# Short-convolution path: first tap and the compression-MLP PSUM copy moved from VectorE to ScalarE, with a new conv scratch layout in p_h

A Trainium2 kernel in raw Bass, reviewed for correctness before it was run.

## The reference

~~~python
import jax, jax.numpy as jnp
from jax import lax
import numpy as np
D_MODEL = 2048
BATCH = 1
SEQ = 256
DEPTH = 1
D_FF = 5632
CONV_WIDTH = 1024
CONV_K = 3
N_HEADS = 16
N_KV = 4
GROUP = N_HEADS // N_KV
HEAD_DIM = 64
ATTN_WIDTH = N_HEADS * HEAD_DIM
MIX_WIDTH = CONV_WIDTH + ATTN_WIDTH
KV_WIDTH = N_KV * HEAD_DIM
CMP_BLOCK = 32
CMP_STRIDE = 16
CMP_HIDDEN = 256
SLC_BLOCK = 64
SLC_TOPK = 16
N_LOCAL = 2
WINDOW = 512
Q_BLOCK = 128
N_GATES = 3
ROPE_THETA = 10000.0
EPS = 1e-6
NEG = -1e30
FORCE = 1e9
IN_WIDTH = 3 * CONV_WIDTH + ATTN_WIDTH + 6 * KV_WIDTH + N_GATES * N_HEADS
kernel_name = "hybrid_conv_nsa_macaron"
def rmsnorm(x, g):
    xf = x.astype(jnp.float32)
    y = xf * lax.rsqrt(jnp.mean(xf * xf, axis=-1, keepdims=True) + EPS)
    return (y * g.astype(jnp.float32)).astype(x.dtype)
def swiglu(h, wg, wu, wd):
    return (jax.nn.silu(h @ wg) * (h @ wu)) @ wd
def rope_tables(s):
    pos = jnp.arange(s, dtype=jnp.float32)
    inv = ROPE_THETA ** (-jnp.arange(0, HEAD_DIM, 2, dtype=jnp.float32) / HEAD_DIM)
    ang = pos[:, None] * inv[None, :]
    return jnp.cos(ang), jnp.sin(ang)
def apply_rope(x, cos, sin):
    x1, x2 = jnp.split(x, 2, axis=-1)
    c = cos[None, :, None, :]
    s = sin[None, :, None, :]
    return jnp.concatenate([x1 * c - x2 * s, x2 * c + x1 * s], axis=-1).astype(x.dtype)
def masked_softmax(s, mask):
    s = jnp.where(mask, s.astype(jnp.float32), NEG)
    return jax.nn.softmax(s, axis=-1) * mask
def short_conv_mixer(h, b_gate, c_gate, conv_w):
    u = c_gate * h
    y = lax.conv_general_dilated(
        u, conv_w[:, None, :].astype(u.dtype), window_strides=(1,),
        padding=[(CONV_K - 1, 0)], dimension_numbers=("NWC", "WIO", "NWC"),
        feature_group_count=CONV_WIDTH)
    return b_gate * y
def compress(tok, w1, w2, pe):
    s = tok.shape[1]
    n_cmp = (s - CMP_BLOCK) // CMP_STRIDE + 1
    idx = jnp.arange(n_cmp)[:, None] * CMP_STRIDE + jnp.arange(CMP_BLOCK)[None, :]
    blocks = tok[:, idx] + pe[None, None, :, None, :]
    hid = jax.nn.gelu(jnp.einsum('bnlhd,ldf->bnhf', blocks, w1))
    return jnp.einsum('bnhf,fd->bnhd', hid, w2)
def nsa_attention(q, kc, vc, ks, vs, kw, vw, gates):
    bsz, s = q.shape[0], q.shape[1]
    n_cmp = kc.shape[1]
    n_slc = s // SLC_BLOCK
    top_k = min(SLC_TOPK, n_slc)
    n_qb = s // Q_BLOCK
    q = (q * (HEAD_DIM ** -0.5)).reshape(bsz, s, N_KV, GROUP, HEAD_DIM)
    gates = gates.reshape(bsz, s, N_KV, GROUP, N_GATES)
    cmp_start = jnp.arange(n_cmp) * CMP_STRIDE
    cmp_end = cmp_start + CMP_BLOCK - 1
    slc_start = jnp.arange(n_slc) * SLC_BLOCK
    overlap = jnp.clip(jnp.minimum(cmp_start[:, None] + CMP_BLOCK, slc_start[None, :] + SLC_BLOCK)
                       - jnp.maximum(cmp_start[:, None], slc_start[None, :]), 0, None)
    overlap = overlap.astype(jnp.float32) / CMP_BLOCK
    ks_blk = ks.reshape(bsz, n_slc, SLC_BLOCK, N_KV, HEAD_DIM).transpose(0, 3, 1, 2, 4)
    vs_blk = vs.reshape(bsz, n_slc, SLC_BLOCK, N_KV, HEAD_DIM).transpose(0, 3, 1, 2, 4)
    kw_pad = jnp.pad(kw, ((0, 0), (WINDOW, 0), (0, 0), (0, 0)))
    vw_pad = jnp.pad(vw, ((0, 0), (WINDOW, 0), (0, 0), (0, 0)))
    bi = jnp.arange(bsz)[:, None, None, None]
    hi = jnp.arange(N_KV)[None, None, :, None]
    jblk = jnp.arange(n_slc)
    def block(c):
        s0 = c * Q_BLOCK
        qc = lax.dynamic_slice_in_dim(q, s0, Q_BLOCK, axis=1)
        gc = lax.dynamic_slice_in_dim(gates, s0, Q_BLOCK, axis=1)
        t = s0 + jnp.arange(Q_BLOCK)
        sc = jnp.einsum('bqhgd,bnhd->bqhgn', qc, kc)
        mc = (cmp_end[None, :] <= t[:, None])[None, :, None, None, :]
        pc = masked_softmax(sc, mc)
        o_cmp = jnp.einsum('bqhgn,bnhd->bqhgd', pc.astype(vc.dtype), vc)
        imp = jnp.einsum('bqhgn,nj->bqhj', pc, overlap)
        tb = t // SLC_BLOCK
        forced = (jblk[None, :] == 0) | ((jblk[None, :] <= tb[:, None])
                                         & (jblk[None, :] > tb[:, None] - N_LOCAL))
        valid = slc_start[None, :] <= t[:, None]
        imp = jnp.where(forced[None, :, None, :], FORCE, imp)
        imp = jnp.where(valid[None, :, None, :], imp, NEG)
        top_val, top_idx = lax.top_k(imp, top_k)
        sel_ok = top_val > 0.5 * NEG
        k_sel = ks_blk[bi, hi, top_idx]
        v_sel = vs_blk[bi, hi, top_idx]
        k_sel = k_sel.reshape(bsz, Q_BLOCK, N_KV, top_k * SLC_BLOCK, HEAD_DIM)
        v_sel = v_sel.reshape(bsz, Q_BLOCK, N_KV, top_k * SLC_BLOCK, HEAD_DIM)
        pos = top_idx[..., None] * SLC_BLOCK + jnp.arange(SLC_BLOCK)
        ms = sel_ok[..., None] & (pos <= t[None, :, None, None, None])
        ms = ms.reshape(bsz, Q_BLOCK, N_KV, 1, top_k * SLC_BLOCK)
        ss = jnp.einsum('bqhgd,bqhmd->bqhgm', qc, k_sel)
        ps = masked_softmax(ss, ms)
        o_slc = jnp.einsum('bqhgm,bqhmd->bqhgd', ps.astype(v_sel.dtype), v_sel)
        kwc = lax.dynamic_slice_in_dim(kw_pad, s0, Q_BLOCK + WINDOW, axis=1)
        vwc = lax.dynamic_slice_in_dim(vw_pad, s0, Q_BLOCK + WINDOW, axis=1)
        p = s0 - WINDOW + jnp.arange(Q_BLOCK + WINDOW)
        dist = t[:, None] - p[None, :]
        mw = ((dist >= 0) & (dist < WINDOW) & (p >= 0)[None, :])[None, :, None, None, :]
        sw = jnp.einsum('bqhgd,bkhd->bqhgk', qc, kwc)
        pw = masked_softmax(sw, mw)
        o_win = jnp.einsum('bqhgk,bkhd->bqhgd', pw.astype(vwc.dtype), vwc)
        o = gc[..., 0:1] * o_cmp + gc[..., 1:2] * o_slc + gc[..., 2:3] * o_win
        return o.reshape(bsz, Q_BLOCK, ATTN_WIDTH)
    out = lax.map(block, jnp.arange(n_qb))
    return out.transpose(1, 0, 2, 3).reshape(bsz, s, ATTN_WIDTH)
def hybrid_mixer(h, w_in, conv_w, cmp_k_w1, cmp_k_w2, cmp_k_pe, cmp_v_w1, cmp_v_w2,
                 cmp_v_pe, conv_out_norm, attn_out_norm, w_out, cos, sin):
    bsz, s, _ = h.shape
    proj = h @ w_in
    sizes = [CONV_WIDTH, CONV_WIDTH, CONV_WIDTH, ATTN_WIDTH] + [KV_WIDTH] * 6
    cuts = list(np.cumsum(sizes))
    (c_h, c_b, c_c, q, k_c, v_c, k_s, v_s, k_w, v_w, g) = jnp.split(proj, cuts, axis=-1)
    y_conv = short_conv_mixer(c_h, c_b, c_c, conv_w)
    hd = lambda a, n: a.reshape(bsz, s, n, HEAD_DIM)
    q = apply_rope(hd(q, N_HEADS), cos, sin)
    k_c = apply_rope(hd(k_c, N_KV), cos, sin)
    k_s = apply_rope(hd(k_s, N_KV), cos, sin)
    k_w = apply_rope(hd(k_w, N_KV), cos, sin)
    kc = compress(k_c, cmp_k_w1, cmp_k_w2, cmp_k_pe)
    vc = compress(hd(v_c, N_KV), cmp_v_w1, cmp_v_w2, cmp_v_pe)
    gates = jax.nn.sigmoid(g).reshape(bsz, s, N_HEADS, N_GATES)
    y_attn = nsa_attention(q, kc, vc, k_s, hd(v_s, N_KV), k_w, hd(v_w, N_KV), gates)
    y = jnp.concatenate([rmsnorm(y_conv, conv_out_norm), rmsnorm(y_attn, attn_out_norm)], axis=-1)
    return y @ w_out
def setup_inputs(seed: int = 0) -> dict:
    key = jax.random.key(seed)
    ks = jax.random.split(key, 24)
    f32 = jnp.float32
    nrm = lambda k, shape, scale: (jax.random.normal(k, shape, f32) * scale)
    gain = lambda k, n: 1.0 + 0.02 * jax.random.normal(k, (DEPTH, n), f32)
    L = DEPTH
    return {
        "x": jax.random.normal(ks[0], (BATCH, SEQ, D_MODEL), f32),
        "ffn1_norm": gain(ks[1], D_MODEL),
        "ffn1_wg": nrm(ks[2], (L, D_MODEL, D_FF), D_MODEL ** -0.5),
        "ffn1_wu": nrm(ks[3], (L, D_MODEL, D_FF), D_MODEL ** -0.5),
        "ffn1_wd": nrm(ks[4], (L, D_FF, D_MODEL), D_FF ** -0.5),
        "mix_norm": gain(ks[5], D_MODEL),
        "w_in": nrm(ks[6], (L, D_MODEL, IN_WIDTH), D_MODEL ** -0.5),
        "conv_w": nrm(ks[7], (L, CONV_K, CONV_WIDTH), CONV_K ** -0.5),
        "cmp_k_w1": nrm(ks[8], (L, CMP_BLOCK, HEAD_DIM, CMP_HIDDEN), (CMP_BLOCK * HEAD_DIM) ** -0.5),
        "cmp_k_w2": nrm(ks[9], (L, CMP_HIDDEN, HEAD_DIM), CMP_HIDDEN ** -0.5),
        "cmp_k_pe": nrm(ks[10], (L, CMP_BLOCK, HEAD_DIM), 0.1),
        "cmp_v_w1": nrm(ks[11], (L, CMP_BLOCK, HEAD_DIM, CMP_HIDDEN), (CMP_BLOCK * HEAD_DIM) ** -0.5),
        "cmp_v_w2": nrm(ks[12], (L, CMP_HIDDEN, HEAD_DIM), CMP_HIDDEN ** -0.5),
        "cmp_v_pe": nrm(ks[13], (L, CMP_BLOCK, HEAD_DIM), 0.1),
        "conv_out_norm": gain(ks[14], CONV_WIDTH),
        "attn_out_norm": gain(ks[15], ATTN_WIDTH),
        "w_out": nrm(ks[16], (L, MIX_WIDTH, D_MODEL), MIX_WIDTH ** -0.5),
        "ffn2_norm": gain(ks[17], D_MODEL),
        "ffn2_wg": nrm(ks[18], (L, D_MODEL, D_FF), D_MODEL ** -0.5),
        "ffn2_wu": nrm(ks[19], (L, D_MODEL, D_FF), D_MODEL ** -0.5),
        "ffn2_wd": nrm(ks[20], (L, D_FF, D_MODEL), D_FF ** -0.5),
        "final_norm": 1.0 + 0.02 * jax.random.normal(ks[21], (D_MODEL,), f32),
    }
def reference(x, ffn1_norm, ffn1_wg, ffn1_wu, ffn1_wd, mix_norm, w_in, conv_w,
              cmp_k_w1, cmp_k_w2, cmp_k_pe, cmp_v_w1, cmp_v_w2, cmp_v_pe,
              conv_out_norm, attn_out_norm, w_out, ffn2_norm, ffn2_wg, ffn2_wu,
              ffn2_wd, final_norm):
    cos, sin = rope_tables(x.shape[1])
    for i in range(DEPTH):
        x = x + 0.5 * swiglu(rmsnorm(x, ffn1_norm[i]), ffn1_wg[i], ffn1_wu[i], ffn1_wd[i])
        x = x + hybrid_mixer(rmsnorm(x, mix_norm[i]), w_in[i], conv_w[i],
                             cmp_k_w1[i], cmp_k_w2[i], cmp_k_pe[i],
                             cmp_v_w1[i], cmp_v_w2[i], cmp_v_pe[i],
                             conv_out_norm[i], attn_out_norm[i], w_out[i], cos, sin)
        x = x + 0.5 * swiglu(rmsnorm(x, ffn2_norm[i]), ffn2_wg[i], ffn2_wu[i], ffn2_wd[i])
    return rmsnorm(x, final_norm)
_drawn_inputs = setup_inputs
def setup_inputs(seed=0):
    import zlib
    import numpy as np
    out = dict(_drawn_inputs(seed))
    spreads = {}
    factors = {'ffn1_norm': 5.03,
     'cmp_k_pe': 5.458,
     'conv_out_norm': 5.827,
     'attn_out_norm': 5.85,
     'ffn2_norm': 8.0,
     'final_norm': 2.747}
    for name, (base, spread) in spreads.items():
        noise = np.random.default_rng([zlib.crc32(name.encode()), seed]).standard_normal(out[name].shape)
        drawn = base * np.exp(spread * noise) if base else spread * noise
        out[name] = __import__('jax').numpy.asarray(drawn.astype(out[name].dtype))
    for name, factor in factors.items():
        out[name] = (out[name] * factor).astype(out[name].dtype)
    return out
~~~

## The kernel before

This version passed the check below.

Parts that the change does not touch are left out, as marked.

~~~python
import concourse.bass as bass
from concourse import mybir
from contextlib import ExitStack
F32 = mybir.dt.float32
F32R = mybir.dt.float32r
BF16 = mybir.dt.bfloat16
ALU = mybir.AluOpType
ACT = mybir.ActivationFunctionType
AX = mybir.AxisListType
P = 128
TOK = 256
NT = TOK // P
DM = 2048
FF = 5632
CH = 512
KD = DM // P
KF = FF // P
NFC = FF // CH
NDC = DM // CH
GK = 2
SLOTS = 4
CONV = 1024
CT = CONV // P
HEADS, KV, GRP, HD = 16, 4, 4, 64
CMP_BLOCK, CMP_STRIDE, CMP_HID = 32, 16, 256
NCMP = (TOK - CMP_BLOCK) // CMP_STRIDE + 1
NCP = 16
EPS = 1e-6
BIG = 1e30
JD = KD // GK
JF = KF // GK
JH = CT // GK
FFN_GROUPS = 2 * NFC * JD + NDC * JF
MIX0 = FFN_GROUPS
N_IN = 11
IN_COL = [3072, 3584, 4608, 5120, 4096, 2560, 512, 1536, 0, 1024, 2048]
# ... lines 37 to 47 left out
MIX_ORDER = mixer_order()
AT = {key: MIX0 + n for n, key in enumerate(MIX_ORDER)}
FFN0 = [0, MIX0 + len(MIX_ORDER)]
END = FFN0[1] + FFN_GROUPS
OUT0 = AT[("out", 0), 0]
TICK0 = AT[("in", CC_UP), 1]
def started(jb):
    return AT[("in", jb), 0]
def done(*job):
    return max(c for (jb, _), c in AT.items() if jb == job) + 1
GATE_COL = 5632
NG = 3 * HEADS
CONV_K_ORDER = [2, 3, 0, 1]
V_FFN1, V_MIX, V_FFN2, V_CONVW, V_GC, V_GA, V_PEK, V_PEV, NVEC = 0, 16, 32, 48, 72, 80, 88, 104, 120
C_ID, C_CAUSAL, C_CMASK, C_BMASK, C_VALID, C_COS, C_SIN, C_ONE = 0, 128, 256, 288, 292, 294, 422, 550
NCONST = 551
# ... lines 64 to 91 left out
def build_program(nc, a, out):
    USE, EXTRA, seen = mixer_banks()
    GU_USE = [NDC, seen[4] + NDC]
    XT_USE = {0: 0, 1: NDC + NFC, 2: seen[4]}
# ... lines 96 to 175 left out
    at[0] = y_at
    ycT_hi = sb("ycT_hi", [P, CT, TOK], F32R)
    y_att = p_q
    blk_f = p_b[:, :, :].rearrange("p t (k m) -> p (t k) m", m=P)
    kvd = p_h[:, :, :].rearrange("p t (v j d) -> p t v j d", v=2, j=KV)
    kT2 = uT[:, :, 0:TOK].rearrange("p (v j) t -> p v j t", v=2)
    at[0] = qk_at
    aT_hi = sb("aT_hi", [P, CT, TOK], F32R)
    aT_lo = sb("aT_lo", [P, CT, TOK], F32R)
    at[0] = blk_at
    w_gate = sb("w_gate", [P, KD, NG])
    wg_hi = sb("wg_hi", [P, KD, NG], F32R)
    wg_lo = sb("wg_lo", [P, KD, NG], F32R)
    gT = sb("gT", [P, TOK])
    at[0] = blk_at
    hidkT = sb("hidkT", [P, 2, KV * NCP])
    hidvT = sb("hidvT", [P, 2, KV, GRP, NCP])
    kcT = sb("kcT", [P, 2, 2, NCP])
    vcb = sb("vcb", [P, 2, GRP, HD])
    pc = sb("pc", [P, NT, HEADS, NCP])
    pcT = sb("pcT", [P, NT, 2, P])
    assert at[0] <= qk_at
    at[0] = top
    ident = consts[:, C_ID:C_ID + P]
    cos_t = consts[:, C_COS:C_COS + NT * HD].rearrange("p (t d) -> p t d", t=NT)
    sin_t = consts[:, C_SIN:C_SIN + NT * HD].rearrange("p (t d) -> p t d", t=NT)
    ones = consts[:, C_ONE:C_ONE + 1]
    def cv(c, n=1):
        lo = (c // 4) * CH + (c % 2) * TOK
        return p_h[:, (c % 4) // 2, lo:lo + n * TOK]
    ctx = ExitStack()
    with ctx:
        ps = ctx.enter_context(nc.psum_tensor("ps", [P, 8, CH], F32))
        sem = lambda n: ctx.enter_context(nc.semaphore(n))
        landed = [sem(f"landed{s}") for s in range(SLOTS)]
        hi_ready = sem("hi_ready")
        lo_ready = sem("lo_ready")
        group_done = sem("group_done")
        x_landed = [sem(f"x_landed{n}") for n in range(NDC)]
        first_landed = sem("first_landed")
        consts_landed = sem("consts_landed")
        small_landed = sem("small_landed")
        gate_w_landed = sem("gate_w_landed")
        g_fin_landed = sem("g_fin_landed")
        masks_ready = sem("masks_ready")
# ... lines 221 to 232 left out
        proj_done = sem("proj_done")
        q_roped = sem("q_roped")
        kvd_ready = sem("kvd_ready")
        ks_roped = sem("ks_roped")
        kT2_ready = sem("kT2_ready")
        pads_zero = sem("pads_zero")
        blk_ready = sem("blk_ready")
        blk_hi_ready = sem("blk_hi_ready")
        blk_lo_ready = sem("blk_lo_ready")
        gates_scaled = sem("gates_scaled")
        gate_w_hi = sem("gate_w_hi")
        gate_w_lo = sem("gate_w_lo")
        gates_exp = sem("gates_exp")
        mins_ready = sem("mins_ready")
        u_ready = sem("u_ready")
        conv_ready = sem("conv_ready")
        ysq_ready = sem("ysq_ready")
        ysum_ready = sem("ysum_ready")
        pool_step = sem("pool_step")
        ycT_hi_ready = sem("ycT_hi_ready")
        ycT_lo_ready = sem("ycT_lo_ready")
        gelu_in = sem("gelu_in")
        gelu_exp = sem("gelu_exp")
        hid_ready = sem("hid_ready")
        cdiff_ready = sem("cdiff_ready")
        cexp_ready = sem("cexp_ready")
        y_att_ready = sem("y_att_ready")
        first_tile_done = sem("first_tile_done")
        final_ssq = [sem(f"final_ssq{t}") for t in range(NT)]
        final_var = [sem(f"final_var{t}") for t in range(NT)]
        final_root = [sem(f"final_root{t}") for t in range(NT)]
# ... lines 264 to 270 left out
        def landed_value(c, i=None, per=0):
            extra = sum(AT[("cmp",), j] <= c and AT[("cmp",), j] % SLOTS == c % SLOTS for j in range(JD))
            return count(16 * (c // SLOTS + 1 + extra), i, 16 * per // SLOTS)
        block = ctx.enter_context(nc.Block())
        @block.sync
        def _(sp):
            def load(c, src, i=None, per=0, halves=None):
# ... lines 278 to 282 left out
                else:
                    sp.dma_start(raw[:, s, :, 0:CMP_HID], halves[0]).then_inc(landed[s], 16)
                    sp.dma_start(raw[:, s, :, CMP_HID:CH], halves[1]).then_inc(landed[s], 16)
            def load_x(n):
                sp.dma_start(x[:, :, n * CH:n * CH + CH], x_in[:, :, n * CH:n * CH + CH]).then_inc(x_landed[n], 16)
            def ffn(f):
# ... lines 289 to 303 left out
                for n in range(NDC):
                    if f == 1 and n == 1:
                        sp.wait_ge(group_done, c)
                        sp.dma_start(g_fin[:, :], a["final_norm"].partition_broadcast(P)).then_inc(g_fin_landed, 16)
                    for j in range(JF):
# ... lines 309 to 329 left out
        def _(pool):
# ... lines 331 to 352 left out
            ins.then_inc(masks_ready, 1)
            pool.wait_ge(group_done, MIX0)
            pool.memset(blk_f, 0.0).then_inc(pads_zero, 1)
            ysq = lambda c: uT[:, c:c + 2, 0:TOK]
            pool.wait_ge(ysq_ready, 2)
            pool.tensor_tensor(ysq(4), ysq(4), ysq(6), ALU.add).then_inc(pool_step, 1)
            pool.wait_ge(ysq_ready, 4)
            pool.tensor_tensor(ysq(0), ysq(0), ysq(2), ALU.add).then_inc(pool_step, 1)
            pool.wait_ge(pool_step, 2)
            pool.tensor_tensor(ysq(0), ysq(0), ysq(4), ALU.add).then_inc(ysum_ready, 1)
        @block.tensor
        def _(pe):
            mm = nc.tensor.matmul
            def group(c, i, per, hi, lo, k, banks, first, last, tiles=range(NT), signal=group_done):
                pe.wait_ge(lo_ready, count(c + 1, i, per))
                s = c % SLOTS
# ... lines 369 to 378 left out
                if signal is not None:
                    ins.then_inc(signal, 1)
            def job(c, n, hi, lo, pair, i=None, per=0, after={}, before={}, ends=True):
                for j in range(n):
                    for f in before.get(j, ()):
# ... lines 384 to 617 left out
            def mixer():
# ... lines 619 to 641 left out
                for (job, j), c in AT.items():
# ... lines 643 to 655 left out
                    else:
                        if j == 0:
                            if n == 0:
                                pe.wait_ge(u_ready, 4)
                            elif n == 1:
                                pe.wait_ge(gelu_in, 1)
                            else:
                                pe.wait_ge(resid_done, 2 * (NDC + n - 1))
# ... lines 664 to 678 left out
        def _(act):
            steps = [0]
            def seq(ins):
                ins.then_inc(act_step, 1)
                steps[0] += 1
# ... lines 684 to 687 left out
            def vectors():
                act.wait_ge(vecs_full, 2)
                act.activation(vecs[:, KD:NVEC], ps[:, 7, KD:NVEC], ACT.Copy).then_inc(vecs_ready, 1)
                act.wait_ge(vecs_ready, 2)
            def hi(c, i=None, per=0):
                act.wait_ge(landed[c % SLOTS], landed_value(c, i, per))
                if c >= SLOTS:
                    act.wait_ge(group_done, count(c - SLOTS + 1, i, per))
                act.activation(w_hi[:, c % SLOTS, :, :], raw[:, c % SLOTS, :, :], ACT.Copy).then_inc(hi_ready, 1)
            def job(c, n, i=None, per=0, after={}):
                for j in range(n):
# ... lines 699 to 721 left out
            def root(phase):
                act.wait_ge(var_done, phase + 1)
                act.activation(var[:, phase, :], var[:, phase, :], ACT.Sqrt).then_inc(root_done, 1)
            def silu(f, n, done, i=None):
                act.wait_ge(group_done, count(done, i, 2 * JD))
                if n or i is not None or f:
                    prev = NFC * f + n - 1
# ... lines 729 to 735 left out
                for t in range(NT):
                    act.activation(gu[:, t, :], ps[:, t, :], ACT.Silu,
                                   scale=rs[:, RS_FFN2 if f else RS_FFN1, t:t + 1]).then_inc(silu_done, 1)
            def gu_operand(f, n, i=None):
                for b in range(2):
# ... lines 741 to 743 left out
                    act.activation(dst, ps[:, 4 + b, :].rearrange("p (k t) -> p k t", k=2),
                                   ACT.Copy).then_inc(operand_hi, 1)
            def ffn(f):
                c = FFN0[f]
# ... lines 748 to 775 left out
            def silu_loop(f, c, i):
                act.wait_ge(group_done, count(c, i, 2 * JD))
                act.wait_ge(rs_done, (RS_FFN2 if f else RS_FFN1) + 1)
                for b in range(2):
                    base = operand_use("gu", f, b, 0)[0]
                    act.wait_ge(full[4 + b], count(base, i, 1))
                for t in range(NT):
                    act.activation(gu[:, t, :], ps[:, t, :], ACT.Silu,
                                   scale=rs[:, RS_FFN2 if f else RS_FFN1, t:t + 1]).then_inc(silu_done, 1)
            def projected(jb):
                act.wait_ge(group_done, done("in", jb))
                if jb == 0:
                    act.wait_ge(rs_done, RS_MIX + 1)
                if jb == CB_UP:
                    act.wait_ge(blk_lo_ready, 1)
                for t in range(NT):
# ... lines 792 to 795 left out
                    else:
                        buf, half = {KS: (p_kv, 0), KW: (p_kv, 1), KC: (p_kvc, 0), CC_UP: (p_cc, 0), CH_UP: (p_h, 1),
                                     CB_UP: (p_b, 1), CH_LO: (p_h, 0), CB_LO: (p_b, 0)}[jb]
                        dst = buf[:, t, half * CH:half * CH + CH]
                    act.activation(dst, src, ACT.Copy, scale=rs[:, RS_MIX, t:t + 1]).then_inc(proj_done, 1)
            def q_operand(n):
                bank, u = USE["q", n]
                act.wait_ge(full[bank], u + 1)
                act.activation(qT[:, 2 * n:2 * n + 2, :], ps[:, bank, :].rearrange("p (k t) -> p k t", k=2),
                               ACT.Copy, scale=-HD ** -0.5).then_inc(free[bank], 1)
            def kT2_operand(n):
                bank, u = USE["kvd", n]
# ... lines 808 to 811 left out
                act.activation(kT2[HD:P, v, j0:j0 + 2, 0:TOK - 1], src[HD:P, :, 1:TOK],
                               ACT.Copy).then_inc(free[bank], 1)
            def kT_operand(jp):
                bank, u = USE["kT", jp]
                act.wait_ge(full[bank], u + 1)
                act.activation(kT[:, jp, :, :], ps[:, bank, :].rearrange("p (b t) -> p b t", b=2),
                               ACT.Copy).then_inc(free[bank], 1)
            def gate_w_load():
                act.wait_ge(group_done, MIX0)
                act.dma_start(w_gate[:, :, :], w_in[:, :, GATE_COL:GATE_COL + NG]).then_inc(gate_w_landed, 16)
            def gate_weights():
                act.wait_ge(gate_w_landed, 16)
                act.activation(wg_hi[:, :, :], w_gate[:, :, :], ACT.Copy).then_inc(gate_w_hi, 1)
            def gate_rows():
                bank, u = USE["gates",]
                act.wait_ge(full[bank], u + 1)
                act.activation(gT[0:NG, :], ps[0:NG, bank, 0:TOK], ACT.Copy).then_inc(free[bank], 1)
            def blocks_hi():
                act.wait_ge(blk_ready, 1)
                act.activation(blk_hi[:, :, :], blk_f, ACT.Copy).then_inc(blk_hi_ready, 1)
            def gate_exp():
                act.wait_ge(gates_scaled, 1)
                act.activation(den[:, :, :, :], den[:, :, :, :], ACT.Exp, scale=-1.0).then_inc(gates_exp, 1)
            def exps(m):
                t = m // HEADS
                nk = (t + 1) * P
                bank, u = USE["QK", m]
                act.wait_ge(mins_ready, m + 1)
                if m >= 2:
                    act.wait_ge(full[4], USE["PT", m - 2][1] + 1)
                for br in range(2):
                    ins = act.activation(prob[:, m % 2, br * nk:br * nk + nk], ps[:, bank, br * nk:br * nk + nk],
                                         ACT.Exp, bias=mins[:, m, br:br + 1], scale=-1.0,
                                         accum_out=sums[:, m, br:br + 1])
                ins.then_inc(free[bank], 1)
            def u_operand(n):
                bank, u = USE["cu", n]
                act.wait_ge(full[bank], u + 1)
                if n == 2:
                    act.wait_ge(blk_ready, 1)
                act.activation(uT[:, 2 * n:2 * n + 2, 2:TOK + 2], ps[:, bank, :].rearrange("p (k t) -> p k t", k=2),
                               ACT.Copy).then_inc(free[bank], 1)
            def conv_squares(n):
                act.wait_ge(conv_ready, {2: 1, 3: 2, 0: 3, 1: 4}[n])
                act.activation(uT[:, 2 * n:2 * n + 2, 0:TOK], cv(2 * n, 2).rearrange("p (k t) -> p k t", k=2),
                               ACT.Square).then_inc(ysq_ready, 1)
            def conv_operand(n):
                act.wait_ge(conv_ready, {2: 1, 3: 2, 0: 3, 1: 4}[n])
                for c in (2 * n, 2 * n + 1):
                    act.activation(ycT_hi[:, c, :], cv(c), ACT.Copy,
                                   scale=vecs[:, V_GC + c:V_GC + c + 1]).then_inc(ycT_hi_ready, 1)
            def gelu():
                act.wait_ge(gelu_in, 2)
                act.activation(scr[:, CH:CH + CMP_HID], scr[:, CH:CH + CMP_HID], ACT.Exp,
                               scale=-1.5957691216057308).then_inc(gelu_exp, 1)
            def compressed_exp():
                act.wait_ge(cdiff_ready, 2)
                act.activation(pc[:, :, :, :], pc[:, :, :, :], ACT.Exp, scale=-1.0).then_inc(cexp_ready, 1)
            def compressed_operand(t):
                bank, u = USE["pcT", t]
                act.wait_ge(full[bank], u + 1)
                act.activation(pcT[:, t, :, :], ps[:, bank, 0:TOK].rearrange("p (k t) -> p k t", k=2),
                               ACT.Copy).then_inc(free[bank], 1)
            def att_square():
                act.wait_ge(y_att_ready, 1)
                for t in range(NT):
                    seq(act.activation(junk[:, :], y_att[:, t, :], ACT.Square, accum_out=ssq[:, RS_ATT, t, 0:1]))
                act.sem_inc(ssq_done, 1)
            def att_operand(n):
                scaled_operand(aT_hi, 4 * n, V_GA, [USE["aT", n, b] for b in range(2)])
            def mixer():
# ... lines 883 to 894 left out
                put(started(KW) + 7, lambda: q_operand(2), lambda: q_operand(3))
                put(started(KC) + 8, lambda: kT_operand(0), lambda: kT_operand(1))
                for m in range(2 * HEADS):
                    put(TICK0 + 2 + m, lambda m=m: exps(m))
                    if m in EXTRA:
                        kind, n = EXTRA[m]
                        if kind == "kvd":
                            put(TICK0 + 2 + m, lambda n=n: kT2_operand(n))
                        elif kind == "cu":
                            put(TICK0 + 2 + m, lambda n=n: u_operand(n))
                        else:
                            put(TICK0 + 3 + m, lambda n=n: conv_squares(n), lambda n=n: conv_operand(n))
                put(started(CB_UP) + 1, blocks_hi)
                o = OUT0
                put(o - 1, lambda: u_operand(0), lambda: u_operand(1))
                put(o + 3, lambda: conv_operand(0), lambda: conv_operand(1), gelu)
                put(o + 4, lambda: conv_squares(0), lambda: conv_squares(1))
                put(o + 6, lambda: root(RS_CONV))
                put(o + 10, compressed_exp)
                put(o + 12, lambda: compressed_operand(0), lambda: compressed_operand(1))
                put(o + 16, lambda: att_operand(0), lambda: att_operand(1), att_square)
                put(o + 18, lambda: root(RS_ATT))
                for n in range(NDC - 1):
                    put(AT[("out", NDC + n + 1), 2], lambda n=n: x_square(RS_FFN2, n, 2 * (2 * NDC + n + 1)))
                    put(AT[("out", NDC + n + 1), 0] + JH, lambda n=n: x_operand(2, n))
                return after
            act.wait_ge(vecs_full, 1)
            act.activation(vecs[:, 0:KD], ps[:, 6, 0:KD], ACT.Copy).then_inc(vecs_ready, 1)
            act.wait_ge(vecs_ready, 1)
            ffn(0)
            mix_after = mixer()
            for c in range(MIX0, FFN0[1]):
# ... lines 927 to 932 left out
            ffn(1)
            seq(act.activation(junk[:, 0:1], ones, ACT.Sqrt))
            for t in range(NT):
                act.wait_ge(resid_done, 8 * NDC - NT + t + 1)
# ... lines 937 to 942 left out
                for q in range(2):
                    cols = slice((2 + q) * CH, (3 + q) * CH)
                    act.activation(y_fin[:, t, cols], y_fin[:, t, cols], ACT.Copy,
                                   scale=rs[:, RS_FINAL, t:t + 1]).then_inc(final_act, 1)
        @block.vector
        def _(dve):
            steps = [0]
            def seq(ins):
                ins.then_inc(dve_step, 1)
                steps[0] += 1
                dve.wait_ge(dve_step, steps[0])
            tt = nc.vector.tensor_tensor
            stt = nc.vector.scalar_tensor_tensor
            def lo(c, i=None, per=0):
                dve.wait_ge(hi_ready, count(c + 1, i, per))
                s = c % SLOTS
# ... lines 959 to 965 left out
            OP_X = {0: 0, 1: 2 * (NDC + NFC), 2: 2 * (NDC + NFC + NDC + 2)}
            OP_GU = [2 * NDC, OP_X[2] + 2 * NDC]
            OP_ATT = 2 * (NDC + NFC + NDC)
# ... lines 969 to 980 left out
            def variance(phase, width, ssq_count, cols=NDC):
# ... lines 982 to 987 left out
                nc.vector.tensor_scalar(var[:, phase, :], src, 1.0 / width, EPS, ALU.mult,
                                        ALU.add).then_inc(var_done, 1)
            def inverse_root(phase):
                dve.wait_ge(root_done, phase + 1)
                nc.vector.reciprocal(rs[:, phase, :], var[:, phase, :]).then_inc(rs_done, 1)
                dve.wait_ge(rs_done, phase + 1)
            def up(f, n, done, i=None):
                dve.wait_ge(group_done, count(done, i, 2 * JD))
                dve.wait_ge(silu_done, count(2 * (NFC * f + n + 1), i, 2))
                for t in range(NT):
                    stt(out=gu[:, t, :], in0=ps[:, 2 + t, :], scalar=rs[:, RS_FFN2 if f else RS_FFN1, t:t + 1],
                        in1=gu[:, t, :], op0=ALU.mult, op1=ALU.mult).then_inc(gu_done, 1)
            def gu_operand(f, n, i=None):
                for b in range(2):
# ... lines 1002 to 1004 left out
                    tt(guT_lo[:, sl, :], ps[:, 4 + b, :].rearrange("p (k t) -> p k t", k=2),
                       guT_hi[:, sl, :].bitcast(F32), ALU.subtract).then_inc(free[4 + b], 1)
            def residual(n, done, pair, scale):
                dve.wait_ge(group_done, done)
                for t in range(NT):
                    xs = x[:, t, n * CH:n * CH + CH]
                    stt(out=xs, in0=ps[:, 2 * pair + t, :], scalar=scale(t), in1=xs,
                        op0=ALU.mult, op1=ALU.add).then_inc(resid_done, 1)
            half = lambda t: 0.5
            def final_gains(n):
                dve.wait_ge(g_fin_landed, 16)
                dve.wait_ge(resid_done, 2 * (3 * NDC + n + 1))
                for t in range(NT):
                    cols = slice(n * CH, n * CH + CH)
                    tt(y_fin[:, t, cols], x[:, t, cols], g_fin[:, cols], ALU.mult).then_inc(xg_ready, 1)
            def ffn(f):
                c = FFN0[f]
# ... lines 1022 to 1082 left out
            def rope_ks(br, t):
                if t == 0:
                    dve.wait_ge(proj_done, 2 * (KS + br + 1))
                v = p_kv[:, t, br * CH:br * CH + KV * HD].rearrange("p (h d) -> p h d", d=HD)
                s = scr[:, 0:KV * HD].rearrange("p (h d) -> p h d", d=HD)
                sh, sa = [P, KV, HD // 2], [P, KV, HD]
                sin = [sin_t[:, t, 0:HD // 2].unsqueeze(1), sin_t[:, t, HD // 2:HD].unsqueeze(1)]
# ... lines 1090 to 1094 left out
                else:
                    seq(ins)
            def blocks():
                for n in range(4):
                    bank, u = USE["kvd", n]
                    dve.wait_ge(free[bank], u + 1)
                dve.wait_ge(pads_zero, 1)
                for v in range(2):
                    toks = kT2[:, v, :, :].rearrange("p j (n s w) -> p s j n w", s=8, w=2)
                    for h in range(2):
                        pe_col = (V_PEK, V_PEV)[v] + 8 * h
                        o = blk_f[:, 8 * h:8 * h + 8, v * KV * NCP:(v + 1) * KV * NCP].rearrange(
                            "p k (j n) -> p k j n", j=KV)[:, :, :, 0:NCMP]
                        pos = vecs[:, pe_col:pe_col + 8].unsqueeze(2).unsqueeze(3).to_broadcast([P, 8, KV, NCMP])
                        ins = tt(o, toks[:, :, :, h:h + NCMP, 0], pos, ALU.add)
                ins.then_inc(blk_ready, 1)
            def gate_weights():
                dve.wait_ge(gate_w_hi, 1)
                tt(wg_lo[:, :, :], w_gate[:, :, :], wg_hi[:, :, :].bitcast(F32), ALU.subtract).then_inc(gate_w_lo, 1)
            def blocks_lo():
                dve.wait_ge(blk_hi_ready, 1)
                tt(blk_lo[:, :, :], blk_f, blk_hi[:, :, :].bitcast(F32), ALU.subtract).then_inc(blk_lo_ready, 1)
            def gates_in():
                bank, u = USE["gatesT",]
                dve.wait_ge(full[bank], u + 1)
                for t in range(NT):
                    ins = nc.vector.tensor_scalar(den[:, t, :, :].rearrange("p h g -> p (h g)"),
                                                  ps[:, bank, t * NG:t * NG + NG], rs[:, RS_MIX, t:t + 1], None,
                                                  ALU.mult)
                ins.then_inc(gates_scaled, 1)
                dve.wait_ge(gates_scaled, 1)
                dve.sem_inc(free[bank], 1)
            def gates_den():
                dve.wait_ge(gates_exp, 1)
                seq(nc.vector.tensor_scalar(den[:, :, :, :], den[:, :, :, :], 1.0, None, ALU.add))
            def score_min(m):
                t = m // HEADS
# ... lines 1132 to 1142 left out
            def weighted(n):
# ... lines 1144 to 1146 left out
                dve.wait_ge(full[bank], u + 1)
                seq(tt(coef[:, :, :], den[:, t, GRP * j:GRP * j + GRP, 1:3], sums[:, m:m + GRP, :], ALU.mult))
                seq(nc.vector.reciprocal(coef[:, :, :], coef[:, :, :]))
                s = scr[:, 0:CH].rearrange("p (h b d) -> p h b d", h=GRP, b=2)
                o = ps[:, bank, :].rearrange("p (h b d) -> p h b d", h=GRP, b=2)
                tt(s, o, coef[:, :, :].unsqueeze(3).to_broadcast([P, GRP, 2, HD]), ALU.mult).then_inc(free[bank], 1)
                dve.wait_ge(free[bank], u + 1)
                seq(tt(y_att[:, t, j * TOK:(j + 1) * TOK].rearrange("p (h d) -> p h d", h=GRP),
                       s[:, :, 0, :], s[:, :, 1, :], ALU.add))
            def conv_input_upper():
                dve.wait_ge(proj_done, 2 * (CH_UP + 1))
                for t in range(NT):
                    xs = p_h[:, t, CH:2 * CH]
                    tt(xs, p_cc[:, t, :], xs, ALU.mult).then_inc(u_ready, 1)
            def conv_input_lower():
                dve.wait_ge(proj_done, 2 * (CH_LO + 1))
                dve.wait_ge(group_done, done("in", CC_LO))
                for t in range(NT):
                    xs = p_h[:, t, 0:CH]
                    stt(out=xs, in0=ps[:, t, :], scalar=rs[:, RS_MIX, t:t + 1], in1=xs, op0=ALU.mult,
                        op1=ALU.mult).then_inc(u_ready, 1)
            def conv_taps(tiles):
                for n in sorted({c // 2 for c in tiles}):
                    bank, u = USE["cu", n]
                    dve.wait_ge(free[bank], u + 1)
                w = lambda tap, c: vecs[:, V_CONVW + tap * CT + c:V_CONVW + tap * CT + c + 1]
                if tiles[0] == 4:
                    seq(nc.vector.memset(uT[:, :, 0:2], 0.0))
                for tap in range(3):
                    for c in tiles:
                        if tap == 0:
                            ins = nc.vector.tensor_scalar(cv(c), uT[:, c, 0:TOK], w(0, c), None, ALU.mult)
                        else:
                            ins = stt(out=cv(c), in0=uT[:, c, tap:tap + TOK], scalar=w(tap, c), in1=cv(c),
                                      op0=ALU.mult, op1=ALU.add)
                    seq(ins)
            def conv_gate(n):
                bank, u = USE["cb", n]
                dve.wait_ge(full[bank], u + 1)
                tt(cv(2 * n, 2), ps[:, bank, :], cv(2 * n, 2), ALU.mult).then_inc(conv_ready, 1)
                dve.wait_ge(conv_ready, {2: 1, 3: 2, 0: 3, 1: 4}[n])
                dve.sem_inc(free[bank], 1)
            def conv_operand(n):
                for q, c in enumerate((2 * n, 2 * n + 1)):
                    dve.wait_ge(ycT_hi_ready, {2: 0, 3: 2, 0: 4, 1: 6}[n] + q + 1)
                    stt(out=ycT_lo[:, c, :], in0=cv(c), scalar=vecs[:, V_GC + c:V_GC + c + 1],
                        in1=ycT_hi[:, c, :].bitcast(F32), op0=ALU.mult, op1=ALU.subtract).then_inc(ycT_lo_ready, 1)
            def conv_variance():
                bank, u = USE["css",]
                dve.wait_ge(full[bank], u + 1)
                nc.vector.tensor_scalar(var[:, RS_CONV, :], ps[:, bank, 0:NT], 1.0 / CONV, EPS, ALU.mult,
                                        ALU.add).then_inc(var_done, 1)
                dve.wait_ge(var_done, RS_CONV + 1)
                dve.sem_inc(free[bank], 1)
            hx, hq = scr[:, 0:CMP_HID], scr[:, CH:CH + CMP_HID]
            def gelu_copy():
                dve.wait_ge(group_done, done("cmp"))
                for v in range(2):
                    ins = nc.vector.tensor_copy(hx[v * HD:v * HD + HD, :],
                                                ps[v * HD:v * HD + HD, 2, v * CMP_HID:(v + 1) * CMP_HID])
                ins.then_inc(gelu_in, 1)
            def gelu_cube():
                dve.wait_ge(gelu_in, 1)
                seq(tt(hq, hx, hx, ALU.mult))
                seq(nc.vector.tensor_scalar(hq, hq, 0.044715, 1.0, ALU.mult, ALU.add))
                tt(hq, hq, hx, ALU.mult).then_inc(gelu_in, 1)
            def gelu_out():
                dve.wait_ge(gelu_exp, 1)
                seq(nc.vector.tensor_scalar(hq, hq, 1.0, None, ALU.add))
                seq(nc.vector.reciprocal(hq, hq))
                tt(hx, hx, hq, ALU.mult).then_inc(hid_ready, 1)
            def hidden_operand():
                bank, u = USE["hidT",]
                dve.wait_ge(full[bank], u + 1)
                src = ps[:, bank, 0:2 * P].rearrange("p (f m) -> p f m", f=2)
                nc.vector.tensor_copy(hidkT[:, :, :], src[:, 0:2, 0:KV * NCP])
# ... lines 1223 to 1226 left out
            def compressed_operands():
                bank, u = USE["kcvc",]
                dve.wait_ge(full[bank], u + 1)
                seq(nc.vector.memset(kcT[:, :, :, :], 0.0))
                for par in range(2):
                    rows_ = slice(par * HD, par * HD + HD)
# ... lines 1233 to 1260 left out
            def compressed_weighted(n):
# ... lines 1262 to 1266 left out
                c = csum[:, t, :].rearrange("p (jp two r) -> p two jp r", two=2, r=GRP)[:, par, :, :]
                tt(s, o, c.unsqueeze(3).to_broadcast([P, 2, GRP, HD]), ALU.mult).then_inc(free[bank], 1)
                dve.wait_ge(free[bank], u + 1)
                y = y_att[:, t, :].rearrange("p (jp two m) -> p two jp m", two=2, m=GRP * HD)[:, par, :, :]
# ... lines 1271 to 1279 left out
            def mixer():
# ... lines 1281 to 1295 left out
                for m in range(2 * HEADS + 2):
# ... lines 1297 to 1300 left out
                        put(c, lambda m=m: score_min(m))
                    if m >= 2 and (m - 2) % GRP == GRP - 1:
                        put(c, lambda n=(m - 2) // GRP: weighted(n))
                    if m in EXTRA and EXTRA[m][0] == "cb":
                        put(c, lambda n=EXTRA[m][1]: conv_gate(n))
                        put(c + 2, lambda n=EXTRA[m][1]: conv_operand(n))
                put(started(CC_UP) + 3, lambda: rope_kc(0))
                put(started(CC_UP) + 5, lambda: rope_kc(1))
                put(started(CB_UP) - 1, blocks)
                put(started(CB_UP) + 2, blocks_lo)
                put(started(CB_UP) + 4, conv_input_upper)
                put(TICK0 + 3 + max(m for m in EXTRA if EXTRA[m][0] == "cu"), lambda: conv_taps([4, 5, 6, 7]))
                o = OUT0
                put(o - 4, conv_input_lower)
                put(o, lambda: conv_taps([0, 1]))
                put(o + 1, gelu_copy, lambda: conv_taps([2, 3]))
                put(o + 2, lambda: conv_gate(0), lambda: conv_gate(1))
                put(o + 3, lambda: conv_operand(0), lambda: conv_operand(1), gelu_cube)
                put(o + 4, gelu_out)
                put(o + 6, conv_variance, lambda: inverse_root(RS_CONV))
                put(o + 7, lambda: residual(0, done("out", 0), 0, conv_scale), hidden_operand)
                put(o + 8, compressed_operands)
                put(o + 10, compressed_min)
                put(o + 11, lambda: compressed_coef(0), lambda: compressed_coef(1))
                put(o + 13, lambda: compressed_weighted(0), lambda: compressed_weighted(1))
                put(o + 14, lambda: compressed_weighted(2), lambda: compressed_weighted(3))
                put(o + 16, lambda: att_operand(0), lambda: att_operand(1))
                put(o + 18, lambda: variance(RS_ATT, CONV, 2 * NDC + 1, cols=1))
                put(o + 19, lambda: inverse_root(RS_ATT))
                for n in range(1, 2 * NDC - 1):
                    put(done("out", n) + (0 if n == 1 else 1), lambda n=n: residual(
                        n % NDC, done("out", n), n % 2, conv_scale if n < NDC else att_scale))
                for n in range(NDC - 1):
                    put(AT[("out", NDC + n + 1), 0] + JH, lambda n=n: x_operand(2, n))
                return after
            ffn(0)
            mix_after = mixer()
            for c in range(MIX0, FFN0[1]):
                lo(c)
                for f in mix_after.pop(c, ()):
                    f()
# ... lines 1342 to 1345 left out
            for t in range(NT):
                if t == 0:
                    dve.wait_ge(first_tile_done, 1)
                else:
                    dve.wait_ge(group_done, END)
                xs = x[:, t, DM - CH:DM]
                stt(out=xs, in0=ps[:, 2 + t, :], scalar=0.5, in1=xs, op0=ALU.mult,
                    op1=ALU.add).then_inc(resid_done, 1)
                dve.wait_ge(resid_done, 8 * NDC - NT + t + 1)
                tt(y_fin[:, t, DM - CH:DM], xs, g_fin[:, DM - CH:DM], ALU.mult).then_inc(xg_ready, 1)
                dve.wait_ge(final_ssq[t], 1)
                v = var[:, RS_FINAL, t:t + 1]
                seq(nc.vector.tensor_reduce(v, ssq[:, RS_FINAL, t, :], axis=AX.X, op=ALU.add))
                nc.vector.tensor_scalar(v, v, 1.0 / DM, EPS, ALU.mult, ALU.add).then_inc(final_var[t], 1)
                dve.wait_ge(final_root[t], 1)
                nc.vector.reciprocal(rs[:, RS_FINAL, t:t + 1], v).then_inc(final_rs[t], 1)
# ... lines 1362 to 1387 left out
_INS = ['x', 'ffn1_norm', 'ffn1_wg', 'ffn1_wu', 'ffn1_wd', 'mix_norm', 'w_in', 'conv_w', 'cmp_k_w1', 'cmp_k_w2',
        'cmp_k_pe', 'cmp_v_w1', 'cmp_v_w2', 'cmp_v_pe', 'conv_out_norm', 'attn_out_norm', 'w_out', 'ffn2_norm',
        'ffn2_wg', 'ffn2_wu', 'ffn2_wd', 'final_norm']
def kernel(**inputs):
# ... lines 1392 to 1397 left out
    for name in _INS + ["shape_consts"]:
        v = shape_constants() if name == "shape_consts" else _np.ascontiguousarray(inputs[name])
        arrays[f"in_{name}_dram"] = v
        args[name] = nc.dram_tensor(f"in_{name}_dram", v.shape, _mybir.dt.from_np(v.dtype), kind="ExternalInput").ap()
    out = nc.dram_tensor("out_0_dram", (1, TOK, DM), _mybir.dt.from_np(_np.dtype("float32")),
# ... lines 1403 to 1407 left out
~~~

## The change

The change takes work off VectorE in the mixer. ScalarE, which already copies the transposed conv input into `uT`, now also computes tap 0 into `cv(c)`, and it takes over the copy of the compression hidden layer out of PSUM. `cv` is laid out again so that channel pair n occupies exactly the columns of `p_h` that transpose n has already read, which lets ScalarE write a pair without waiting for the other one. The two zero pad columns of `uT` are cleared right after `blocks`, and a new semaphore `tap0_ready` hands each channel tile to VectorE for taps 1 and 2.

~~~diff
--- before.py
+++ after.py
@@ -199,11 +199,12 @@
     ident = consts[:, C_ID:C_ID + P]
     cos_t = consts[:, C_COS:C_COS + NT * HD].rearrange("p (t d) -> p t d", t=NT)
     sin_t = consts[:, C_SIN:C_SIN + NT * HD].rearrange("p (t d) -> p t d", t=NT)
     ones = consts[:, C_ONE:C_ONE + 1]
-    def cv(c, n=1):
-        lo = (c // 4) * CH + (c % 2) * TOK
-        return p_h[:, (c % 4) // 2, lo:lo + n * TOK]
+    def cv(c):
+        return p_h[:, c % 2, c // 2 * TOK:c // 2 * TOK + TOK]
+    def cv_pair(n):
+        return p_h[:, :, n * TOK:n * TOK + TOK]
     ctx = ExitStack()
     with ctx:
         ps = ctx.enter_context(nc.psum_tensor("ps", [P, 8, CH], F32))
         sem = lambda n: ctx.enter_context(nc.semaphore(n))
@@ -244,8 +245,9 @@
         gate_w_lo = sem("gate_w_lo")
         gates_exp = sem("gates_exp")
         mins_ready = sem("mins_ready")
         u_ready = sem("u_ready")
+        tap0_ready = sem("tap0_ready")
         conv_ready = sem("conv_ready")
         ysq_ready = sem("ysq_ready")
         ysum_ready = sem("ysum_ready")
         pool_step = sem("pool_step")
@@ -847,20 +849,29 @@
             def u_operand(n):
                 bank, u = USE["cu", n]
                 act.wait_ge(full[bank], u + 1)
                 if n == 2:
-                    act.wait_ge(blk_ready, 1)
+                    act.wait_ge(pads_zero, 2)
                 act.activation(uT[:, 2 * n:2 * n + 2, 2:TOK + 2], ps[:, bank, :].rearrange("p (k t) -> p k t", k=2),
                                ACT.Copy).then_inc(free[bank], 1)
+                act.wait_ge(free[bank], u + 1)
+                for c in (2 * n, 2 * n + 1):
+                    act.activation(cv(c), uT[:, c, 0:TOK], ACT.Copy,
+                                   scale=vecs[:, V_CONVW + c:V_CONVW + c + 1]).then_inc(tap0_ready, 1)
             def conv_squares(n):
                 act.wait_ge(conv_ready, {2: 1, 3: 2, 0: 3, 1: 4}[n])
-                act.activation(uT[:, 2 * n:2 * n + 2, 0:TOK], cv(2 * n, 2).rearrange("p (k t) -> p k t", k=2),
-                               ACT.Square).then_inc(ysq_ready, 1)
+                act.activation(uT[:, 2 * n:2 * n + 2, 0:TOK], cv_pair(n), ACT.Square).then_inc(ysq_ready, 1)
             def conv_operand(n):
                 act.wait_ge(conv_ready, {2: 1, 3: 2, 0: 3, 1: 4}[n])
                 for c in (2 * n, 2 * n + 1):
                     act.activation(ycT_hi[:, c, :], cv(c), ACT.Copy,
                                    scale=vecs[:, V_GC + c:V_GC + c + 1]).then_inc(ycT_hi_ready, 1)
+            def gelu_copy():
+                act.wait_ge(group_done, done("cmp"))
+                for v in range(2):
+                    ins = act.activation(scr[v * HD:v * HD + HD, 0:CMP_HID],
+                                         ps[v * HD:v * HD + HD, 2, v * CMP_HID:(v + 1) * CMP_HID], ACT.Copy)
+                ins.then_inc(gelu_in, 1)
             def gelu():
                 act.wait_ge(gelu_in, 2)
                 act.activation(scr[:, CH:CH + CMP_HID], scr[:, CH:CH + CMP_HID], ACT.Exp,
                                scale=-1.5957691216057308).then_inc(gelu_exp, 1)
@@ -906,10 +917,11 @@
                             put(TICK0 + 3 + m, lambda n=n: conv_squares(n), lambda n=n: conv_operand(n))
                 put(started(CB_UP) + 1, blocks_hi)
                 o = OUT0
                 put(o - 1, lambda: u_operand(0), lambda: u_operand(1))
-                put(o + 3, lambda: conv_operand(0), lambda: conv_operand(1), gelu)
-                put(o + 4, lambda: conv_squares(0), lambda: conv_squares(1))
+                put(o + 1, gelu_copy)
+                put(o + 3, lambda: conv_operand(0), lambda: conv_operand(1))
+                put(o + 4, gelu, lambda: conv_squares(0), lambda: conv_squares(1))
                 put(o + 6, lambda: root(RS_CONV))
                 put(o + 10, compressed_exp)
                 put(o + 12, lambda: compressed_operand(0), lambda: compressed_operand(1))
                 put(o + 16, lambda: att_operand(0), lambda: att_operand(1), att_square)
@@ -1107,8 +1119,10 @@
                             "p k (j n) -> p k j n", j=KV)[:, :, :, 0:NCMP]
                         pos = vecs[:, pe_col:pe_col + 8].unsqueeze(2).unsqueeze(3).to_broadcast([P, 8, KV, NCMP])
                         ins = tt(o, toks[:, :, :, h:h + NCMP, 0], pos, ALU.add)
                 ins.then_inc(blk_ready, 1)
+                dve.wait_ge(blk_ready, 1)
+                nc.vector.memset(uT[:, :, 0:2], 0.0).then_inc(pads_zero, 1)
             def gate_weights():
                 dve.wait_ge(gate_w_hi, 1)
                 tt(wg_lo[:, :, :], w_gate[:, :, :], wg_hi[:, :, :].bitcast(F32), ALU.subtract).then_inc(gate_w_lo, 1)
             def blocks_lo():
@@ -1169,22 +1183,19 @@
                 for n in sorted({c // 2 for c in tiles}):
                     bank, u = USE["cu", n]
                     dve.wait_ge(free[bank], u + 1)
                 w = lambda tap, c: vecs[:, V_CONVW + tap * CT + c:V_CONVW + tap * CT + c + 1]
-                if tiles[0] == 4:
-                    seq(nc.vector.memset(uT[:, :, 0:2], 0.0))
-                for tap in range(3):
+                for tap in (1, 2):
                     for c in tiles:
-                        if tap == 0:
-                            ins = nc.vector.tensor_scalar(cv(c), uT[:, c, 0:TOK], w(0, c), None, ALU.mult)
-                        else:
-                            ins = stt(out=cv(c), in0=uT[:, c, tap:tap + TOK], scalar=w(tap, c), in1=cv(c),
-                                      op0=ALU.mult, op1=ALU.add)
+                        if tap == 1:
+                            dve.wait_ge(tap0_ready, (c + 4) % CT + 1)
+                        ins = stt(out=cv(c), in0=uT[:, c, tap:tap + TOK], scalar=w(tap, c), in1=cv(c),
+                                  op0=ALU.mult, op1=ALU.add)
                     seq(ins)
             def conv_gate(n):
                 bank, u = USE["cb", n]
                 dve.wait_ge(full[bank], u + 1)
-                tt(cv(2 * n, 2), ps[:, bank, :], cv(2 * n, 2), ALU.mult).then_inc(conv_ready, 1)
+                tt(cv_pair(n), ps[:, bank, :].rearrange("p (k t) -> p k t", k=2), cv_pair(n), ALU.mult).then_inc(conv_ready, 1)
                 dve.wait_ge(conv_ready, {2: 1, 3: 2, 0: 3, 1: 4}[n])
                 dve.sem_inc(free[bank], 1)
             def conv_operand(n):
                 for q, c in enumerate((2 * n, 2 * n + 1)):
@@ -1198,14 +1209,8 @@
                                         ALU.add).then_inc(var_done, 1)
                 dve.wait_ge(var_done, RS_CONV + 1)
                 dve.sem_inc(free[bank], 1)
             hx, hq = scr[:, 0:CMP_HID], scr[:, CH:CH + CMP_HID]
-            def gelu_copy():
-                dve.wait_ge(group_done, done("cmp"))
-                for v in range(2):
-                    ins = nc.vector.tensor_copy(hx[v * HD:v * HD + HD, :],
-                                                ps[v * HD:v * HD + HD, 2, v * CMP_HID:(v + 1) * CMP_HID])
-                ins.then_inc(gelu_in, 1)
             def gelu_cube():
                 dve.wait_ge(gelu_in, 1)
                 seq(tt(hq, hx, hx, ALU.mult))
                 seq(nc.vector.tensor_scalar(hq, hq, 0.044715, 1.0, ALU.mult, ALU.add))
@@ -1312,9 +1317,9 @@
                 put(TICK0 + 3 + max(m for m in EXTRA if EXTRA[m][0] == "cu"), lambda: conv_taps([4, 5, 6, 7]))
                 o = OUT0
                 put(o - 4, conv_input_lower)
                 put(o, lambda: conv_taps([0, 1]))
-                put(o + 1, gelu_copy, lambda: conv_taps([2, 3]))
+                put(o + 1, lambda: conv_taps([2, 3]))
                 put(o + 2, lambda: conv_gate(0), lambda: conv_gate(1))
                 put(o + 3, lambda: conv_operand(0), lambda: conv_operand(1), gelu_cube)
                 put(o + 4, gelu_out)
                 put(o + 6, conv_variance, lambda: inverse_root(RS_CONV))
~~~

## The check

The check is the build for the chip, then a run in the instruction-level simulator with its race detector on. The run must end, and the outputs must be finite and agree with the reference within bounds. The ways it can end:

A. it passes
B. a data race: two accesses to the same memory (SBUF, PSUM or DRAM) that nothing orders, a PSUM bank conflict among them
C. a semaphore race: a wait that different increments can meet, or an increment or clear that is not ordered with a wait and can change what the wait sees
D. deadlock or hang: instructions wait on each other for ever, whether the build finds the cycle, the simulator stops, or the run times out
E. NaN or inf turns up in an output or on the way
F. wrong values: finite, but they differ from the reference by more than the check allows
G. a read of memory that was never written or still holds another tile's data, or an access out of bounds
H. the build refuses the kernel: no space, an operand or instruction that the hardware rules do not allow, or a check of the builder such as low-precision accumulation
I. the chip stops the program with an error

## The review, before the run

**Layout of `cv`.**
- The new `cv(c)` is `p_h[:, c % 2, c // 2 * TOK : +TOK]`. Tiles 4 and 5 lie at columns 512:768 of token tiles 0 and 1, and tiles 6 and 7 at 768:1024.
- Channel pair n of the conv input occupies columns n·256 to n·256+255 of both token tiles, the same bytes.
- So `u_operand(n)` overwrites only what transpose n consumed, and `act.wait_ge(full[bank], u + 1)` orders that. PE may still be reading pair 3 while pair 2 is written; the two are disjoint.
- Under the old layout this early write would have hit the other pair's input. Tile 5 lay at `p_h[:, 0, 768:1024]`, which is pair 3's source.
- `cv_pair(n)[:, k]` equals `cv(2n+k)`. It matches the `(k t)` split of the bank in `conv_gate` and the `uT[:, 2n:2n+2, 0:TOK]` output in `conv_squares`.

**Pads and `kT2`.**
- `kT2` aliases `uT[:, :, 0:TOK]`. The memset of `uT[:, :, 0:2]` follows `dve.wait_ge(blk_ready, 1)`, so the reads in `blocks` have ended.
- `blocks` itself waits for all four kvd copies through `free`, so no ScalarE write to `kT2` is pending.
- `pads_zero` now has two incrementers. Pool makes it 1, VectorE waits for 1 inside `blocks`, and only then makes it 2, so the increments are chained.
- ScalarE waits for 2 at n == 2, the first conv pair, and pairs 3, 0 and 1 follow in its program order. That wait also covers the dropped `blk_ready` wait.

**Tap 0.**
- ScalarE waits on its own `free[bank]` increment before reading `uT[:, c, 0:TOK]`. Columns 0:2 are zeroed and 2:258 written, so nothing read is uninitialised.
- Increments run 4,5 then 6,7 then 0,1 then 2,3, giving counts 1 to 8. The wait `(c + 4) % CT + 1` gives 1,2,3,4 for tiles 4 to 7 and 5,6,7,8 for tiles 0 to 3.
- Taps 1 and 2 are separated by `seq(ins)`.
- `conv_squares` overwrites `uT` only after `conv_ready`, which follows the taps on VectorE.
- The tap order and the fp32 multiply-adds are unchanged. Copy with a `vecs` scale is already used by `conv_operand`.

**`gelu_copy` on ScalarE.**
- It reads bank 2 after `group_done` reaches `done("cmp")`. PE writes that pair again only in output job 1, after `pe.wait_ge(gelu_in, 1)`. No bank conflict.
- `gelu_in` becomes 1 from ScalarE. VectorE waits for 1 and makes it 2, and ScalarE waits for 2. The increments are chained.
- The two 64-partition slices fill all 128 rows of `hx`.

**Least trusted place: `scr`.**
- ScalarE now writes `scr[:, 0:256]`, which VectorE used through `weighted` (`scr[:, 0:CH]`). Program order no longer separates the two.
- The last `weighted` comes at m = 33, about `TICK0 + 35`. Six input jobs of 8 groups start at `TICK0 - 1`.
- `conv_input_lower` at o − 4 waits for the last input job, and the 8 compression groups end after it. Their last group is then near `TICK0 + 54`.
- `weighted` ends in `seq`. Later `lo(c)` increments `lo_ready`, PE waits on that, and `group_done` reaches ScalarE. The chain is complete with wide margin.
- Later VectorE writes to `hx` come after the `gelu_in` wait. Later buffers that relied on VectorE having seen compression finish are ordered through `ycT_hi_ready`, `gelu_in` or `full`.

**Progress.**
- At o + 1 ScalarE has issued `hi(o+1)`, as VectorE had issued `lo(o+1)` before. The compression groups need nothing ScalarE does later.
- At o + 3 ScalarE's `conv_operand` needs VectorE's gates from o + 2. VectorE's `conv_operand` then needs `ycT_hi_ready`, and `gelu_cube` follows.
- ScalarE's `gelu` at o + 4 comes after that, and `hi(o+4)` precedes it, so VectorE's `lo(o+4)` and `gelu_out` can proceed. No cycle.

**Build.** One semaphore is added. Shapes match, `conv_gate` has one PSUM input, and both visible `cv(c, 2)` callers were converted. The unseen parts of the schedule are the remaining risk.

Chances: A 89%, B 4%, C 2%, D 2%, E 0.5%, F 1%, G 0.5%, H 0.9%, I 0.1%.

Forecast: A

## The result

The version passed the check.

## An earlier try

An earlier version of this change failed with a data race:

~~~text
RaceCondition: Single-core race (core 0)
READ(p_h_76) without proper synchronization with prior op WRITE(p_h_76) which is Activation instruction #507, but this READ is only synchronized with Activation instructions through #505.
Prior Instruction I-7725 : ACT Activation out=[dt.float32@p_h_76_set+768:[[2048, 128], [1, 256]]] in=[dt.float32@uT_78_set+1290:[[2064, 128], [1, 256]], 0, dt.float32@vecs_51_set+53:[[120, 128], [1, 1]], 0] func=ActivationFunctionType.Copy  update:S[tap0_ready]++1
Current Instruction I-4061 :  PE Matmult wait:S[bank_free7]>=16 out=[dt.float32@ps_set+3584:[[4096, 128], [1, 128]]] in=[dt.float32@consts_49_set:[[551, 128], [1, 128]], dt.float32@p_h_76_set+768:[[2048, 128], [1, 128]]] start_tensor_calc=True stop_tensor_calc=True is_transpose=True tile_size=(128, 128) tile_position=(0, 0) 
~~~

From that version to this one:

~~~diff
--- before.py
+++ after.py
@@ -194,21 +194,22 @@
     vcb = sb("vcb", [P, 2, GRP, HD])
     pc = sb("pc", [P, NT, HEADS, NCP])
     pcT = sb("pcT", [P, NT, 2, P])
     assert at[0] <= qk_at
     at[0] = top
     ident = consts[:, C_ID:C_ID + P]
     cos_t = consts[:, C_COS:C_COS + NT * HD].rearrange("p (t d) -> p t d", t=NT)
     sin_t = consts[:, C_SIN:C_SIN + NT * HD].rearrange("p (t d) -> p t d", t=NT)
     ones = consts[:, C_ONE:C_ONE + 1]
-    def cv(c, n=1):
-        lo = (c // 4) * CH + (c % 2) * TOK
-        return p_h[:, (c % 4) // 2, lo:lo + n * TOK]
+    def cv(c):
+        return p_h[:, c % 2, c // 2 * TOK:c // 2 * TOK + TOK]
+    def cv_pair(n):
+        return p_h[:, :, n * TOK:n * TOK + TOK]
     ctx = ExitStack()
     with ctx:
         ps = ctx.enter_context(nc.psum_tensor("ps", [P, 8, CH], F32))
         sem = lambda n: ctx.enter_context(nc.semaphore(n))
         landed = [sem(f"landed{s}") for s in range(SLOTS)]
         hi_ready = sem("hi_ready")
         lo_ready = sem("lo_ready")
         group_done = sem("group_done")
         x_landed = [sem(f"x_landed{n}") for n in range(NDC)]
@@ -852,20 +853,19 @@
                     act.wait_ge(pads_zero, 2)
                 act.activation(uT[:, 2 * n:2 * n + 2, 2:TOK + 2], ps[:, bank, :].rearrange("p (k t) -> p k t", k=2),
                                ACT.Copy).then_inc(free[bank], 1)
                 act.wait_ge(free[bank], u + 1)
                 for c in (2 * n, 2 * n + 1):
                     act.activation(cv(c), uT[:, c, 0:TOK], ACT.Copy,
                                    scale=vecs[:, V_CONVW + c:V_CONVW + c + 1]).then_inc(tap0_ready, 1)
             def conv_squares(n):
                 act.wait_ge(conv_ready, {2: 1, 3: 2, 0: 3, 1: 4}[n])
-                act.activation(uT[:, 2 * n:2 * n + 2, 0:TOK], cv(2 * n, 2).rearrange("p (k t) -> p k t", k=2),
-                               ACT.Square).then_inc(ysq_ready, 1)
+                act.activation(uT[:, 2 * n:2 * n + 2, 0:TOK], cv_pair(n), ACT.Square).then_inc(ysq_ready, 1)
             def conv_operand(n):
                 act.wait_ge(conv_ready, {2: 1, 3: 2, 0: 3, 1: 4}[n])
                 for c in (2 * n, 2 * n + 1):
                     act.activation(ycT_hi[:, c, :], cv(c), ACT.Copy,
                                    scale=vecs[:, V_GC + c:V_GC + c + 1]).then_inc(ycT_hi_ready, 1)
             def gelu_copy():
                 act.wait_ge(group_done, done("cmp"))
                 for v in range(2):
                     ins = act.activation(scr[v * HD:v * HD + HD, 0:CMP_HID],
@@ -1188,19 +1188,19 @@
                     for c in tiles:
                         if tap == 1:
                             dve.wait_ge(tap0_ready, (c + 4) % CT + 1)
                         ins = stt(out=cv(c), in0=uT[:, c, tap:tap + TOK], scalar=w(tap, c), in1=cv(c),
                                   op0=ALU.mult, op1=ALU.add)
                     seq(ins)
             def conv_gate(n):
                 bank, u = USE["cb", n]
                 dve.wait_ge(full[bank], u + 1)
-                tt(cv(2 * n, 2), ps[:, bank, :], cv(2 * n, 2), ALU.mult).then_inc(conv_ready, 1)
+                tt(cv_pair(n), ps[:, bank, :].rearrange("p (k t) -> p k t", k=2), cv_pair(n), ALU.mult).then_inc(conv_ready, 1)
                 dve.wait_ge(conv_ready, {2: 1, 3: 2, 0: 3, 1: 4}[n])
                 dve.sem_inc(free[bank], 1)
             def conv_operand(n):
                 for q, c in enumerate((2 * n, 2 * n + 1)):
                     dve.wait_ge(ycT_hi_ready, {2: 0, 3: 2, 0: 4, 1: 6}[n] + q + 1)
                     stt(out=ycT_lo[:, c, :], in0=cv(c), scalar=vecs[:, V_GC + c:V_GC + c + 1],
                         in1=ycT_hi[:, c, :].bitcast(F32), op0=ALU.mult, op1=ALU.subtract).then_inc(ycT_lo_ready, 1)
             def conv_variance():
                 bank, u = USE["css",]
~~~

## Which parts matter

Each of these was run through the same check:

- the change without its part at lines 1111 to 1111 (from `def gate_weights():`) of the kernel before: deadlocked ("DeadlockException: Deadlock detected! / simulate(): machine quiescent with 23 timeline(s) still parked — deadlock: /   core 0 I-10117: parked on DeviceAcquire { device: Engine { engine: Pool, component: WAIT_STAGE }, role: OTHER, parts: DeviceParts { mask: 65535, mode: 0 } }")

## Why

The riskiest place is the early write into `p_h`. ScalarE now writes `cv(c)` as soon as its own pair is copied, while PE may still be transposing another pair of the raw conv input that lives in the same buffer.

The earlier try decides this, because it differs from the passing version only in the layout of `cv` and its users. Its message shows an Activation that reads `uT` at element 1290. With rows of 258 that is tile 5, and `vecs` element 53 is V_CONVW + 5. It writes `p_h` at 768.

The old formula gives the same place: `lo = (c // 4) * CH + (c % 2) * TOK` is 512 + 256 for c = 5, in token tile 0. PE's transpose reads `p_h` from 768 for 128 columns, and those columns are the raw input of pair 3. So tap 0 of pair 2 wrote over pair 3's source before PE was ordered to have read it.

The previous kernel passed with the old layout. For the upper half, its `conv_taps([4, 5, 6, 7])` waited on `free` for both pairs before VectorE wrote any of those tiles. For the lower half, `conv_taps([0, 1])` waited only for pair 0, though tile 1 lay on pair 1's source; the order there must come from the schedule, part of which is left out.

With `return p_h[:, c % 2, c // 2 * TOK:c // 2 * TOK + TOK]`, tiles 4 and 5 take columns 512:768 of the two token tiles. Those are the bytes that transpose 2 itself read. `act.wait_ge(full[bank], u + 1)` at the top of `u_operand` then orders the write after those reads, and the pairs are disjoint. `cv_pair(n)` keeps the same order, so `conv_gate` and `conv_squares` match the bank's `(k t)` split.

The second place is the pad columns. Tap 0 reads `uT[:, c, 0:TOK]`, and columns 0:2 must be zero by then. They also alias `kT2`, which `blocks` reads.

On VectorE, `blocks` waits for `pads_zero` at 1 (Pool's memset of `blk_f`), then waits for `blk_ready`, clears the pads and raises `pads_zero` to 2. ScalarE waits for 2 at n == 2, and its other pairs follow in program order.

The run with the insertion before `def gate_weights():` left out deadlocked. Without it, Pool's increment is the only one. ScalarE's `u_operand(2)` waits for a 2 that nothing supplies. `conv_squares` comes later in ScalarE's order, and Pool's `pool.wait_ge(ysq_ready, 2)` needs it. The message names a parked Pool instruction, which fits this chain, but it does not name the semaphore.

That run removed the wait and the memset together. It does not show what happens if only `dve.wait_ge(blk_ready, 1)` is dropped, or if the memset comes before the reads in `blocks` (not run).

Within ScalarE, `act.wait_ge(free[bank], u + 1)` stands between the copy into `uT` and the tap that reads it. The Trainium skill's VectorE page reports stale same-engine reads without such a wait, including a case on ScalarE. Leaving this one out was not run.

For the handover, `tap0_ready` counts 1 to 8 in the order 4, 5, 6, 7, 0, 1, 2, 3. `(c + 4) % CT + 1` gives each tile its own place in that order.

For `gelu_copy`, `gelu_in` goes to 1 on ScalarE and to 2 on VectorE, the second step after the first. PE reuses the bank pair only after `pe.wait_ge(gelu_in, 1)`. The `scr` columns that ScalarE now writes were used by `weighted` on VectorE. The pass shows the detector found no gap there, but the lines that fix the order of the jobs are left out, so the exact chain is inferred.

## On a chip

The pass says nothing about how much time the move to ScalarE saves, and no timing is shown. By the Trainium skill's ScalarE page, the scale is applied in fp32 with a single rounding and Copy is in every table set. The page gives identity a budget of 1 ULP and does not list Copy by name there, so results bit-equal to VectorE's are not established; a chip run is not shown.

## The review in hindsight

The review forecast A and was right. The deciding step was the byte comparison: channel pair n occupies "the same bytes" as the new `cv` pair. It also named what the old layout would have done: "Tile 5 lay at `p_h[:, 0, 768:1024]`, which is pair 3's source." That is the earlier try's race, down to the offset in the message.

It also followed `pads_zero` through both incrementers to the wait for 2, which is the count whose missing increment deadlocked the run with that part left out.

The weaker step is in the `scr` paragraph. "Their last group is then near `TICK0 + 54`" depends on the order of the jobs, which lies in lines left out. The chain from `lo_ready` to `group_done` that follows is the sound form of the argument, but that it covers the last `weighted`, and with "wide margin", rests on that inferred position.

## What to carry to other kernels

When a write that shares a buffer with its source is issued earlier, work out with offsets whose input it covers. Check whether each piece of an in-place layout covers only what its own wait has shown to be read; where it does not, some other order, such as an earlier wait for all pieces, must carry the safety. When a wait is raised to a higher count, find the line that supplies the last increment: without it the waiting engine and everything that depends on it stop, and the tool may name a different engine.
